# A change to a kernel

A Trainium2 kernel in Tile. Each change is traced through the code before it is run; then its result is given, and at the end why.

## The inputs

From the reference program:

~~~python
D_MODEL = 1024
BATCH = 1
SEQ = 1024
DEPTH = 1
MEM_LEN = 256
M_HEADS = 4
M_DQK = 128
M_DV = 256
CHUNK = 128
CONV_K = 4
D_HEADS = 8
D_HD = 64
D_DV = 2 * D_HD
Q_BLOCK = 128
C_HEADS = 4
C_DQK = 128
C_DV = 256
D_FF = 4 * D_MODEL
N_BRANCH = 3
EPS = 1e-6
M_QK_W = M_HEADS * M_DQK
M_V_W = M_HEADS * M_DV
D_Q_W = D_HEADS * 2 * D_HD
D_V_W = D_HEADS * D_DV
C_Q_W = C_HEADS * C_DQK
C_V_W = C_HEADS * C_DV
IN_SPLIT_SIZES = (M_QK_W, M_QK_W, M_V_W, M_HEADS, M_HEADS, M_V_W, D_Q_W, D_Q_W, D_V_W, C_Q_W)
IN_COLS = sum(IN_SPLIT_SIZES)
kernel_name = 'hybrid_mlstm_diffattn_memxattn_block'
_drawn_inputs = setup_inputs
def setup_inputs(seed: int = 0) -> dict:
    key = jax.random.key(seed)
    ks = iter(jax.random.split(key, 40))
    def nrm(shape, scale):
        return scale * jax.random.normal(next(ks), shape, jnp.float32)
    def gain(shape):
        return 1.0 + nrm(shape, 0.02)
    L = DEPTH
    return {
        'x': nrm((BATCH, SEQ, D_MODEL), 1.0),
        'mem': nrm((BATCH, MEM_LEN, D_MODEL), 1.0),
        'norm_mix_g': gain((L, D_MODEL)),
        'w_in': nrm((L, D_MODEL, IN_COLS), D_MODEL ** -0.5),
        'b_igate': nrm((L, M_HEADS), 0.1),
        'b_fgate': jnp.linspace(3.0, 6.0, M_HEADS, dtype=jnp.float32)[None, :] + nrm((L, M_HEADS), 0.1),
        'conv_w': nrm((L, CONV_K, 2 * M_QK_W), CONV_K ** -0.5),
        'conv_b': nrm((L, 2 * M_QK_W), 0.02),
        'm_norm_g': gain((L, M_V_W)),
        'dq_norm_g': gain((L, D_HD)),
        'dk_norm_g': gain((L, D_HD)),
        'lam_q1': nrm((L, D_HD), 0.1),
        'lam_k1': nrm((L, D_HD), 0.1),
        'lam_q2': nrm((L, D_HD), 0.1),
        'lam_k2': nrm((L, D_HD), 0.1),
        'subln_g': gain((L, D_DV)),
        'cq_norm_g': gain((L, C_DQK)),
        'ck_norm_g': gain((L, C_DQK)),
        'mem_norm_g': gain((L, D_MODEL)),
        'w_mem_kv': nrm((L, D_MODEL, C_Q_W + C_V_W), D_MODEL ** -0.5),
        'w_gate': nrm((L, D_MODEL, N_BRANCH * D_MODEL), D_MODEL ** -0.5),
        'b_gate': nrm((L, N_BRANCH * D_MODEL), 0.02),
        'w_proj_m': nrm((L, M_V_W, D_MODEL), M_V_W ** -0.5),
        'w_proj_d': nrm((L, D_V_W, D_MODEL), D_V_W ** -0.5),
        'w_proj_c': nrm((L, C_V_W, D_MODEL), C_V_W ** -0.5),
        'w_out': nrm((L, D_MODEL, D_MODEL), D_MODEL ** -0.5),
        'norm_mlp_g': gain((L, D_MODEL)),
        'w_up': nrm((L, D_MODEL, D_FF), D_MODEL ** -0.5),
        'w_down': nrm((L, D_FF, D_MODEL), D_FF ** -0.5),
    }
def setup_inputs(seed=0):
    import zlib
    import numpy as np
    out = dict(_drawn_inputs(seed))
    spreads = {}
    factors = {'norm_mix_g': 2.979,
     'b_igate': 64.0,
     'conv_b': 61.391,
     'm_norm_g': 46.861,
     'dq_norm_g': 6.212,
     'dk_norm_g': 6.11,
     'lam_k2': 3.673,
     'subln_g': 34.201,
     'cq_norm_g': 8.0,
     'ck_norm_g': 8.0,
     'mem_norm_g': 8.0,
     'b_gate': 8.0,
     'norm_mlp_g': 8.98}
    for name, (base, spread) in spreads.items():
        noise = np.random.default_rng([zlib.crc32(name.encode()), seed]).standard_normal(out[name].shape)
        drawn = base * np.exp(spread * noise) if base else spread * noise
        out[name] = __import__('jax').numpy.asarray(drawn.astype(out[name].dtype))
    for name, factor in factors.items():
        out[name] = (out[name] * factor).astype(out[name].dtype)
    return out
~~~

## The kernel

This version passes the check below. Parts that the changes do not touch are left out, as marked.

~~~python
import math
from contextlib import ExitStack, contextmanager
import numpy as np
import concourse.bass as bass
import concourse.tile as tile
from concourse import mybir
from concourse.masks import make_identity
F32 = mybir.dt.float32
F32R = mybir.dt.float32r
AF = mybir.ActivationFunctionType
ALU = mybir.AluOpType
AX = mybir.AxisListType
PSUM = bass.MemoryType.PSUM
P = 128
D = 1024
S = 1024
NT = 8
NK = 8
EPS = 1e-6
# ... lines 20 to 28 left out
    def tile(self, shape, dt, tag, name):
        return self.pools[int(tag[-1])].tile(shape, dt, tag=tag, name=name)
# ... lines 31 to 33 left out
    def tile(self, *a, **k):
        self.i += 1
        return self.pools[self.i % len(self.pools)].tile(*a, **k)
# ... lines 37 to 44 left out
class Layer:
    def __init__(self, tc, a, out):
        self.tc, self.nc, self.a, self.out = tc, tc.nc, a, out
        self.V, self.A = tc.nc.vector, tc.nc.scalar
        self.n = 0
    def name(self, s):
        self.n += 1
        return f"{s}_{self.n}"
# ... lines 53 to 72 left out
    def split(self, hi, lo, src, scale=None):
# ... lines 74 to 77 left out
        else:
            nc.scalar.activation(hi, src, AF.Copy, scale=scale)
            nc.vector.scalar_tensor_tensor(out=lo, in0=src, scalar=scale, in1=f32(hi), op0=ALU.mult, op1=ALU.subtract)
# ... lines 81 to 91 left out
    def rsqrt_mean(self, r, ss, width, n):
        g = self.nc.gpsimd
        g.tensor_scalar(r, ss, 1.0 / width, EPS, op0=ALU.mult, op1=ALU.add)
        g.tensor_tensor(out=r, in0=r, in1=self.mhalf[:, 0:n], op=ALU.pow)
# ... lines 96 to 137 left out
    def consts(self, tmp):
# ... lines 139 to 141 left out
        self.mhalf = cp.tile([P, 32], F32, name="mhalf")
        nc.gpsimd.memset(self.mhalf, -0.5)
# ... lines 144 to 159 left out
        nc.vector.scalar_tensor_tensor(
            out=d[:, 33:34], in0=v[:, R_CQ : R_CQ + 1], scalar=128.0**-0.5, in1=v[:, R_CK : R_CK + 1],
            op0=ALU.mult, op1=ALU.mult,
        )
        self.gc = d[:, 33:34]
        nc.vector.scalar_tensor_tensor(
            out=d[:, 34:35], in0=v[:, R_DQ : R_DQ + 1], scalar=64.0**-0.5, in1=v[:, R_DK : R_DK + 1],
            op0=ALU.mult, op1=ALU.mult,
# ... lines 168 to 180 left out
    def norm_rows(self, src, r1, scr):
        nc = self.nc
        nc.scalar.activation(scr, src, AF.Square, accum_out=r1)
        self.rsqrt_mean(r1, r1, D, 1)
        nc.vector.tensor_scalar_mul(src, src, r1)
    def mem_kv(self, pool, tmp, xs):
# ... lines 187 to 201 left out
        self.mv = pool.tile([P, 2, 2, D], F32R, name="mv")
# ... lines 203 to 210 left out
        for t in range(2):
# ... lines 212 to 214 left out
            scr = tmp.tile([P, D], F32, tag="sq", name=self.name("scr"))
# ... lines 216 to 218 left out
            self.rsqrt_mean(r4, r4, 128, 4)
            for h in range(4):
                nc.vector.tensor_scalar_mul(kr[:, h * P : (h + 1) * P], kr[:, h * P : (h + 1) * P], r4[:, h : h + 1])
            pt = self.tp_tile()
            for h in range(4):
                nc.tensor.transpose(pt[:, h * P : (h + 1) * P], kr[:, h * P : (h + 1) * P], self.ident)
            p4 = pt.rearrange("p (h t) -> p h t", h=4)
# ... lines 226 to 233 left out
    def phase_x(self, kv, tmp):
        nc, a = self.nc, self.a
        def load(src, tag):
            x = tmp.tile([P, D], F32, tag=tag, name=self.name(tag))
            nc.sync.dma_start(x, src)
            return x
        def norm(x):
            r = tmp.tile([P, 1], F32, tag="r1", name=self.name("r1"))
            scr = tmp.tile([P, D], F32, tag="sq", name=self.name("scr"))
# ... lines 243 to 248 left out
        xs = [load(a["x"][t * P : (t + 1) * P, :], "xk") for t in range(NT)]
# ... lines 250 to 267 left out
    def branch_c(self, pool):
        nc, a = self.nc, self.a
        V = nc.vector
# ... lines 271 to 273 left out
        def stream():
            for t in range(NT):
# ... lines 276 to 287 left out
                self.rsqrt_mean(r4, r4, 128, 4)
# ... lines 289 to 293 left out
        def turn(t):
            pt = self.tp_tile()
            for h in range(4):
                self.transpose(pt[:, h * P : (h + 1) * P], Q[t][0][:, h * P : (h + 1) * P])
            qT = pool.tile([P, 2, 512], F32R, tag="cqT", name=self.name("cqT"))
            self.split(qT[:, 0], qT[:, 1], pt, self.gc)
            Q[t].append(qT)
        def scores(t):
# ... lines 302 to 310 left out
            V.scalar_tensor_tensor(out=mx[:, 4:8], in0=mx[:, 0:4], scalar=-1.0, in1=r4, op0=ALU.mult, op1=ALU.mult)
            pe = pool.tile([P, D], F32, tag="cpe", name=self.name("cpe"))
# ... lines 313 to 323 left out
        def ptr(hf, h, j):
            pt = self.tp_tile()
            for i in range(4):
                c = h * 256 + j * P
                self.transpose(pt[:, i * P : (i + 1) * P], pr[hf * 4 + i][:, c : c + P])
            t = pool.tile([P, 2, 512], F32R, tag="cpT", name=self.name("cpT"))
            self.split(t[:, 0], t[:, 1], pt)
# ... lines 331 to 346 left out
        add = lambda p, f, *x: items.append((p, lambda: f(*x)))
        for t in range(NT):
# ... lines 349 to 413 left out
    def m_gates(self, pool, gi, gf):
        nc = self.nc
        V = nc.vector
# ... lines 417 to 431 left out
        V.tensor_scalar(s, w, 1.0 / 15, 1.0 / 13, op0=ALU.mult, op1=ALU.add)
# ... lines 433 to 435 left out
        V.scalar_tensor_tensor(out=s, in0=s, scalar=2.0, in1=u, op0=ALU.mult, op1=ALU.mult)
        V.scalar_tensor_tensor(out=s, in0=f_, scalar=0.0, in1=s, op0=ALU.min, op1=ALU.subtract)
        V.memset(z, 0.0)
        V.tensor_tensor_scan(b, s, z, 0.0, op0=ALU.add, op1=ALU.add)
        V.tensor_sub(aa, i_, b)
        V.tensor_tensor_scan(ca, aa, aa, NEG, op0=ALU.max, op1=ALU.max)
# ... lines 442 to 484 left out
    def branch_m(self, pool, gp, tail):
        nc, a = self.nc, self.a
        V, G = nc.vector, nc.gpsimd
# ... lines 488 to 497 left out
        wqk, wv, wo = ({} for _ in range(3))
# ... lines 499 to 539 left out
        def conv(hd, hf, j, ps):
# ... lines 541 to 551 left out
            V.tensor_scalar(
                c, x[:, 3:515], cw(3), self.vec[:, R_CB + ft : R_CB + ft + 1], op0=ALU.mult, op1=ALU.add
            )
            for q in range(3):
                V.scalar_tensor_tensor(out=c, in0=x[:, q : q + 512], scalar=cw(q), in1=c, op0=ALU.mult, op1=ALU.add)
            th = pool.tile([P, 512], F32, tag="cth", name=self.name("cth"))
            nc.scalar.activation(th, c, AF.Tanh, scale=0.5)
            V.scalar_tensor_tensor(out=c, in0=th, scalar=1.0, in1=c, op0=ALU.add, op1=ALU.mult)
# ... lines 560 to 578 left out
        def krows(hd, hf):
            h = H[hd, hf]
            k_ = h["cv"][1]
            pt = self.tp_tile()
            for i in range(4):
                self.transpose(pt[:, i * P : (i + 1) * P], k_[:, i * P : (i + 1) * P])
            ks = pool.tile([P, 2, 512], F32R, tag="ks", name=self.name("ks"))
            for i in range(4):
                s = slice(i * P, (i + 1) * P)
                r = W + hf * 16 + hd + i * 4
                self.split(ks[:, 0, s], ks[:, 1, s], pt[:, s], self.gcol[:, r : r + 1])
# ... lines 590 to 606 left out
        def scores(hd, hf):
            h = H[hd, hf]
            qh, kh, ngb = h[0], h[1], h["ngb"]
            st = self.tp_tile()
            for i in range(4):
                s = slice(i * P, (i + 1) * P)
                self.mm3(st[:, s], (kh[:, 0, s], kh[:, 1, s]), (qh[:, 0, s], qh[:, 1, s]), True, True)
            V.tensor_mul(ngb, ngb, st)
# ... lines 615 to 617 left out
        def chunk(hd, hf, i):
# ... lines 619 to 629 left out
            C, Ch = H.get("C"), H.get("Ch")
            if t < NT - 1:
# ... lines 632 to 635 left out
            if t < NT - 1:
# ... lines 637 to 639 left out
                else:
                    V.scalar_tensor_tensor(
                        out=Cn, in0=C, scalar=self.decay[:, r : r + 1], in1=up, op0=ALU.mult, op1=ALU.add
# ... lines 643 to 653 left out
            if i == 3:
                self.rsqrt_mean(ss[:, 4:8], ss[:, 0:4], 256, 4)
        def final(hd, hf, m):
# ... lines 657 to 664 left out
            pt = self.tp_tile()
            for i in range(4):
                self.transpose(pt[:, i * P : (i + 1) * P], hS[:, i, m * P : (m + 1) * P])
            V.scalar_tensor_tensor(out=tho, in0=tho, scalar=1.0, in1=pt, op0=ALU.add, op1=ALU.mult)
# ... lines 669 to 677 left out
        def stream():
            for t in range(NT):
# ... lines 680 to 701 left out
        add = lambda p, f, *x: items.append((p, lambda: f(*x)))
# ... lines 703 to 723 left out
        for n in range(8):
# ... lines 725 to 727 left out
            kt, st, ch, fi = (9, 2, 14, 34) if n == 0 else (-2, 2, 7, 33) if n == 1 else (-16, -8, 3, 29)
            if n >= 1:
                add(e + kt - 6, inter, hd, hf)
                add(e + st - 4, decays, hd, hf)
            else:
                add(e + 9, inter, hd, hf)
                add(e + 9, decays, hd, hf)
                st = 10
            add(e + kt, krows, hd, hf)
            add(e + st, scores, hd, hf)
# ... lines 738 to 764 left out
    def d_gemm(self, pool, kv):
        nc = self.nc
        V, A = self.V, self.A
        self.after, self.prep = [], []
        def turns(raws, rr, vh):
# ... lines 770 to 772 left out
            def turn(c):
                pt = self.other_tile()
                for i in range(4):
                    self.transpose(pt[:, i * P : (i + 1) * P], raws[i][:, c].rearrange("p a d -> p (a d)"))
                return pt
            def q_(c):
                lo = slice(64 - c * 64, 128 - c * 64)
                pt = turn(c)
                A.activation(qT[:, c], pt, AF.Copy, scale=self.gd)
                V.scalar_tensor_tensor(
                    out=qT[lo, c], in0=pt[lo], scalar=self.gd[lo], in1=f32(qT[lo, c]), op0=ALU.mult, op1=ALU.subtract
# ... lines 784 to 788 left out
            def k_(c):
                pt = turn(2 + c)
                A.copy(kd[:, c], pt)
                V.tensor_sub(kl[:, c], pt, f32(kd[:, c]))
# ... lines 793 to 795 left out
            return [(lambda: q_(0), none), (lambda: q_(1), scale), (lambda: k_(0), none), (lambda: k_(1), none)]
        def evict(ps, i, raws, vh, rr):
# ... lines 798 to 805 left out
            def rest():
                V.tensor_reduce(rr[:, i], scr.rearrange("p (a d) -> p a d", a=4), axis=AX.X, op=ALU.add)
                if i == 3:
                    rl = rr.rearrange("p a b -> p (a b)")
                    self.rsqrt_mean(rl, rl, 64, 16)
# ... lines 811 to 826 left out
    def branch_d(self, pool, dw):
        nc = self.nc
        self.pinned = True
        V, A = self.V, self.A = InOrder(self.tc, nc.vector), InOrder(self.tc, nc.scalar)
# ... lines 831 to 841 left out
        def ahead(tile):
            for _ in range((1, 1, 1, 1, 1, 1, 0, 2)[tile % 8]):
# ... lines 844 to 846 left out
                elif len(self.dw.get(7, ())) == NK:
# ... lines 848 to 852 left out
        def scores(s, c):
# ... lines 854 to 857 left out
            if c == 0:
                info[s] = [
                    [pool.tile([P, D], F32, tag=f"dpe{q}", name=self.name("dpe")) for q in range(2)],
# ... lines 861 to 864 left out
            q_ = qT[:, c, i * P : (i + 1) * P]
            for h2 in range(hf + 1):
                w_ = 512 if h2 < hf else (i + 1) * P
                o = sc[:, h2 * 512 : h2 * 512 + w_]
                self.mm(o, q_, kv[hd * 2 + h2][1][:, c, 0:w_], start=True, stop=False)
                self.mm(o, q_, kv[hd * 2 + h2][2][:, c, 0:w_], start=False, stop=True)
            V.tensor_tensor_reduce(
                out=sc[:, 0:n], in0=sc[:, 0:n], in1=self.tmask[:, D - n : D], scale=1.0, scalar=-3.0e38,
                op0=ALU.add, op1=ALU.max, accum_out=t8[:, c : c + 1],
            )
            V.scalar_tensor_tensor(
                out=t8[:, 2 + c : 3 + c], in0=t8[:, c : c + 1], scalar=-1.0, in1=rr[:, i, c : c + 1],
                op0=ALU.mult, op1=ALU.mult,
# ... lines 878 to 884 left out
        def combine(s):
# ... lines 886 to 888 left out
            V.scalar_tensor_tensor(
                out=t8[:, 7:8], in0=t8[:, 7:8], scalar=t8[:, 4:5], in1=self.nlam, op0=ALU.mult, op1=ALU.mult
            )
            V.scalar_tensor_tensor(
                out=pe[0][:, 0:n], in0=pe[1][:, 0:n], scalar=t8[:, 7:8], in1=pe[0][:, 0:n], op0=ALU.mult, op1=ALU.add
            )
        def turn(s, h2):
            hf, i = divmod(s % 8, 4)
            nb = 4 if h2 < hf else i + 1
            pt = self.tp_tile()
            for j in range(nb):
                c0 = (h2 * 4 + j) * P
                self.transpose(pt[:, j * P : (j + 1) * P], info[s][0][0][:, c0 : c0 + P])
# ... lines 902 to 904 left out
            return (
                lambda: A.copy(aT[:, 0, 0:n], pt[:, 0:n]),
                lambda: V.tensor_sub(aT[:, 1, 0:n], pt[:, 0:n], f32(aT[:, 0, 0:n])),
            )
        def values(s):
# ... lines 910 to 928 left out
            V.scalar_tensor_tensor(
                out=o[:, i], in0=po[:, 128:256], scalar=t8[:, 6:7], in1=o[:, i], op0=ALU.mult, op1=ALU.add
            )
        def norm(hh, part):
            o = oS[hh]
            if part == 0:
# ... lines 935 to 937 left out
            if part == 1:
                so = pool.tile([P, 4], F32, tag="dso", name=self.name("dso"))
                V.tensor_reduce(so, sums[hh].rearrange("p (a d) -> p a d", a=4), axis=AX.X, op=ALU.add)
                self.rsqrt_mean(so, so, 128, 4)
                sums[hh] = so
            if part == 2:
                V.tensor_mul(o, o, sums[hh].unsqueeze(2).broadcast_to([P, 4, P]))
            if part == 3:
                pt = self.tp_tile()
                for i in range(4):
                    self.transpose(pt[:, i * P : (i + 1) * P], o[:, i])
                y = pool.tile([P, 512], F32, tag="y", name=self.name("yd"))
                A.activation(y, pt, AF.Copy, scale=self.gsub)
# ... lines 951 to 1013 left out
        self.V, self.A = nc.vector, nc.scalar
# ... lines 1015 to 1022 left out
    def mlp(self, one, gl, sp, rb, ssq, E):
        tc, nc, a = self.tc, self.nc, self.a
        V0, S0, A0, G0 = nc.vector, nc.sync, nc.scalar, nc.gpsimd
        V, S, A, G = (InOrder(tc, e) for e in (V0, S0, A0, G0))
        half = lambda d, f, hf: d[f, :, hf * 512 : (hf + 1) * 512]
        one_ = lambda n: E(name=n, bufs=1)
        xo2, xo3, acc0, wop1, xtp, xrp, xo0, xo1, wr0, wr1, wop2, top, wop3, ev, wr3, wr2 = (
            one_(n)
            for n in (
                "xo2", "xo3", "acc0", "wop1", "xtp", "xrp", "xo0", "xo1", "wr0", "wr1", "wop2", "top", "wop3", "ev",
                "wr3", "wr2",
            )
        )
        slots = (xo0, xo1, xo2, xo3)
        wrp, wop = Ring([wr0, wr1, wr2, wr3]), Ring([wop1, wop2, wop3])
        self.pinned = True
        mv = self.mm
        ups = [(0, (0, 1)), (1, (0, 1, 2, 3)), (0, (2, 3))] + [(u, (0, 1, 2, 3)) for u in range(2, 16)]
        srcs = [a["wup"][u][:, kp] for u, kps in ups for kp in kps]
        nup = len(srcs)
        srcs += [a["wdown"][g][:, q] for g, qs in self.PASSES for q in qs]
        raws, W = [], []
        def raw(S=S):
            n = len(raws)
            if n < len(srcs):
                r = wrp.tile([P, 8, P], F32, tag="wraw", name=self.name("wraw"))
                S.dma_start(r[:, 0:4], srcs[n])
                raws.append(r)
        def wsum(n, G=G):
            if n < len(srcs):
                r = raws[n]
                G.tensor_add(r[:, 4], r[:, 0], r[:, 3])
                G.tensor_sub(r[:, 5], r[:, 4], r[:, 1])
                G.tensor_sub(r[:, 6], r[:, 1], r[:, 0])
                G.tensor_sub(r[:, 7], r[:, 2], r[:, 5])
        def wsp(A=A, V=V):
            m = len(W)
            if m < len(srcs):
                wo = wop.tile([P, 7, 2, P], F32R, tag="wo", name=self.name("wo"))
                split(wo[:, :, 0], wo[:, :, 1], raws[m][:, 1:8], A, V)
                W.append(wo)
        def split(hi, lo, src, A=A, V=V):
            A.copy(hi, src)
            V.tensor_sub(lo, src, f32(hi))
        def sums(b, V=V, G=G):
            t = xtp.tile([P, 4, 512], F32, tag="xt", name=self.name("xts"))
            G.tensor_sub(t[:, 2], b[:, 2], b[:, 0])
            V.tensor_sub(t[:, 0], b[:, 0], b[:, 1])
            V.tensor_sub(t[:, 1], b[:, 2], t[:, 0])
            V.tensor_sub(t[:, 3], b[:, 3], t[:, 1])
            return t
        X = {}
        def up_x(kp, A=A, V=V, G=G):
            b = xrp.tile([P, 4, 512], F32, tag="xr", name=self.name("xr"))
            S0.dma_start(
                b.rearrange("p (k h) n -> p k (h n)", k=2), self.h2d[2 * kp : 2 * kp + 2].rearrange("k p n -> p k n")
            )
            xo = slots[kp].tile([P, 7, 2, 512], F32R, tag="xo", name=self.name("xo"))
            X[-1, kp] = [(xo[:, j, 0], xo[:, j, 1]) for j in range(7)]
            t = sums(b, V, G)
            return (
                lambda: split(xo[:, 0:3, 0], xo[:, 0:3, 1], b[:, 1:4], A, V),
                lambda: split(xo[:, 3:7, 0], xo[:, 3:7, 1], t, A, V),
            )
        parts = {}
        def down_load(q):
            if q == 0:
                pools = [(gl[0], "gl", 0, 1), (gl[1], "gl", 1, 1), (sp, "ssq", 2, 1), (top, "top", 3, 4)]
            else:
                pools = [(slots[(q - 1) % 4], "xo", 0, 7)]
            parts[q] = []
            for p_, tag, i, n in pools:
                t = p_.tile([P, n, 2, 512], F32R, tag=tag, name=self.name("xd"))
                for c0 in range(0, n, 4):
                    c1 = min(c0 + 4, n)
                    S.dma_start(f32(t[:, c0:c1, 1]), self.rd[q, :, i + c0 : i + c1])
                parts[q] += [t[:, c0 : min(c0 + 2, n)] for c0 in range(0, n, 2)]
            X[1, q] = [(t[:, j, 0], t[:, j, 1]) for t in parts[q] for j in range(t.shape[1])]
        def down_split(q):
            t = parts[q].pop(0)
            split(t[:, :, 0], t[:, :, 1], f32(t[:, :, 1]))
        todo = {}
        def at(n, f):
            todo.setdefault(n, []).append(f)
        n0 = {}
        m = nup
        for g, qs in self.PASSES:
            for q in qs:
                n0.setdefault(q, []).append(m)
                m += 1
        at(nup - 20, lambda: down_load(0))
# ... lines 1114 to 1123 stand in the diff
        def combine(ms, psum):
            m1, m2, m6, m7, m4, m5, m3 = ms
            u2, c11, u3, c21 = m1, m2, m7, m4
            if psum:
                u2, c11, u3, c21 = (tl(n) for n in ("u2", "c11", "u3", "c21"))
                A.copy(u2, m1)
            V.tensor_add(c11, u2, m2)
            V.tensor_add(u2, u2, m6)
            V.tensor_add(u3, u2, m7)
            V.tensor_add(c21, u3, m4)
            yield u2, c11, u3, c21
            V.tensor_add(u3, u3, m5)
            V.tensor_add(u2, u2, m5)
# ... lines 1137 to 1151 stand in the diff
            S.dma_start(self.rd[u, :, 3:7], hid.pop(u))
        tt = top.tile([P, 2704], F32, tag="top", name="pt_dg")
        dg = tt[:, 1536:2560].rearrange("p (t n) -> p t n", t=NT)
        ones = tt[:, 2560:2688]
        G0.memset(ones, 1.0)
        st = tt[:, 2688 : 2688 + NT]
        def rstd():
            bank = yield
            ps = self.pw.tile([P, 512], F32, tag=bank, name=self.name("px"))
            for t in range(NT):
                self.mm(ps[:, t : t + 1], ssq[:, t * P : (t + 1) * P], ones[:, 0:1], start=True, stop=True)
            V.tensor_copy(st, ps[:, 0:NT])
            self.rsqrt_mean(st, st, D, NT)
            bank = yield
            for t in range(NT):
                V.tensor_scalar_mul(dg[:, t], self.ident, st[:, t : t + 1])
            for hf in range(2):
                bank = yield
                ps = self.pw.tile([P, 512], F32, tag=bank, name=self.name("px"))
                for i in range(4):
                    self.mm(ps[:, i * P : (i + 1) * P], ones, dg[:, hf * 4 + i], start=True, stop=True)
                A.copy(rb[:, hf * 512 : (hf + 1) * 512], ps)
            yield
        rs = rstd()
        next(rs)
        un = (A0, V0, G0)
        for m in range(3):
            raw(S0)
            wsum(m, G0)
            if m < 2:
                wsp(A0, V0)
        for kp in range(2):
            for f in up_x(kp, *un):
                f()
        raw(S0)
        wsum(3, G0)
        raw(S0)
        late = list(up_x(2, *un))
        for i in range(2):
            at(i, lambda: late.pop(0)())
        at(2, lambda: late.extend(up_x(3)))
        for i in range(2):
# ... lines 1194 to 1203 stand in the diff
                if f:
                    S.dma_start(f, x)
        def acc_tiles(g):
            if g == 0:
                t = [acc0.tile([P, 512], F32, name=f"acc{i}") for i in range(8)]
                accs["x"] = t.pop()
            if g == 1:
                t = [tl(n) for n in ("u2", "c11", "u3", "c21")]
                r = one.tile([P, D], F32, tag="rb2", name="acc_rb")
                t += [r[:, 0:512], r[:, 512:], accs["x"]]
            if g == 2:
                x = xrp.tile([P, 4, 512], F32, tag="xr", name="acc_xr")
                y = xtp.tile([P, 4, 512], F32, tag="xt", name="acc_xt")
                t = [y[:, i] for i in range(4)] + [x[:, i] for i in range(3)]
            if g == 3:
                t = []
                for p_, tag in ((gl[0], "gl"), (gl[1], "gl"), (sp, "ssq")):
                    x = p_.tile([P, 2, 512], F32, tag=tag, name=self.name("acc_y"))
                    t += [x[:, 0], x[:, 1]]
                t.append(top.tile([P, 512], F32, tag="top", name="acc_t"))
            accs[g] = t
            for j, f, hf in ((1, 0, 1), (6, 0, 0), (4, 1, 1), (5, 1, 0)):
                S.dma_start(t[j], half(self.x1d, 2 * g + f, hf))
        runs = [(u, kps, -1) for u, kps in ups] + [(g, qs, 1) for g, qs in self.PASSES]
        last = len(runs) - 1
        n = -1
        seen = {}
        for r, (u, kps, ph) in enumerate(runs):
            bank = lambda j: f"p{(7 * r + j + 4) % 8}"
            ps = [self.pw.tile([P, 512], F32, tag=bank(j), name=self.name(f"p{j}")) for j in range(7)]
            for run in (kps[0:1], kps[1:2], kps[2:4]) if r == last else [(q,) for q in kps]:
                n += len(run)
                for j, (l, x) in enumerate(self.PROD):
# ... lines 1237 to 1253 stand in the diff
                    part = [tt[:, i * 512 : (i + 1) * 512] for i in range(3)] + [
                        g_.tile([P, 512], F32, tag="gl", name=self.name("pt")) for g_ in gl
                    ]
                    q_ = sp.tile([P, D], F32, tag="ssq", name="pt5")
                    part += [q_[:, 0:512], q_[:, 512:]]
                    for t, m in zip(part, ps):
                        A.copy(t, m)
                elif r == 2:
                    for t, m in zip(part, ps):
                        V.tensor_add(t, t, m)
                    h = combine(part, False)
                    c0 = []
                    at(n + 1, lambda h=h: c0.extend(next(h)))
                    at(n + 2, lambda h=h: next(h))
                    at(n + 3, lambda: squares(0, c0))
                    at(n + 4, lambda: sums_up(0))
                    at(n + 5, lambda: store(0))
                else:
# ... lines 1272 to 1284 stand in the diff
            g = u
            seen[g] = seen.get(g, 0) + 1
            a1, a2, a6, a7, a4, a5, a3 = A_ = accs[g]
            add = V.tensor_add
# ... lines 1289 to 1301 stand in the diff
            if r == last:
                m1, m2, m6, m7, m4, m5, m3 = ps
                A.copy(a1, m1)
                add(a2, a2, m2)
                add(a2, a2, a1)
                o(0, 1, a2)
                add(a1, a1, m6)
                add(a6, a6, a1)
                add(a1, a1, m7)
                add(a4, a4, a1)
                add(a4, a4, m4)
                o(1, 1, a4)
                add(a7, a7, a1)
                add(a7, a7, m5)
                o(1, 0, a7)
                add(a6, a6, m5)
                add(a6, a6, m3)
                o(0, 0, a6)
            elif fin or (g == 3 and seen[g] == 3):
                o = lambda f, hf: half(self.out, 2 * g + f, hf) if fin else None
                ends += [
                    (o(0, 1), a2, a1), (None, a6, a1), (None, a7, a6), (o(1, 1), a4, a7), (o(1, 0), a7, a5),
                    (None, a6, a5), (o(0, 0), a6, a3),
                ]
        assert not todo and not ends, todo
        self.pinned = False
    def k_tiles(self, pool, rawp, src):
        out = []
        for k in range(NK):
            raw = rawp.tile([P, D], F32, tag="kraw", name=self.name("kraw"))
            self.nc.sync.dma_start(raw, src[k])
            t = pool.tile([P, 2, D], F32R, tag="kt", name=self.name("kt"))
            self.split(t[:, 0], t[:, 1], raw)
            out.append(t)
        return out
    def group(self, w, x, use, outer):
        q4 = [(m, hf) for m in range(2) for hf in range(2)]
        def step(ps, m, hf, k):
            c = slice(m * P, (m + 1) * P)
            self.mm3(ps, (w[k][0][:, c], w[k][1][:, c]), (x(k, 0, hf), x(k, 1, hf)), k == 0, k == NK - 1)
        if outer:
            ps = [self.mm_tile() for _ in q4]
            for k in range(NK):
                for p, (m, hf) in zip(ps, q4):
                    step(p, m, hf, k)
            for p, (m, hf) in zip(ps, q4):
                use(m, hf, p)
        else:
            for m, hf in q4:
                p = self.mm_tile()
                for k in range(NK):
                    step(p, m, hf, k)
                use(m, hf, p)
    def tail(self):
        tc, nc, a = self.tc, self.nc, self.a
        V, G = nc.vector, nc.gpsimd
        half = lambda d, f, hf: d[f, :, hf * 512 : (hf + 1) * 512]
        cut = lambda t, i, hf: t[:, i, hf * 512 : (hf + 1) * 512]
        def fetch(d, f, hf):
            t = self.gl.tile([P, 512], F32, tag="gl", name=self.name("gl"))
            nc.sync.dma_start(t, half(d, f, hf))
            return t
        c9 = ExitStack()
        with ExitStack() as c0:
            E = lambda *x, **k: c0.enter_context(tc.tile_pool(*x, **k))
            one = E(name="tone", bufs=1)
            rb = one.tile([P, D], F32, tag="rb2", name="rb2")
            sp = E(name="ssq", bufs=1)
            ssq = sp.tile([P, D], F32, tag="ssq", name="ssq")
            gl = [E(name=f"gl{i}", bufs=1) for i in range(2)]
            self.gl = Ring(gl)
            with ExitStack() as c1:
                E = lambda *x, **k: c1.enter_context(tc.tile_pool(*x, **k))
                self.pmm, self.kmm, self.nmm = Banks(E, "pmm2"), 8, 3
                if True:
                    mtp = E(name="mtp", bufs=1)
                    mlp = E(name="mlp", bufs=16)
                    op = E(name="op", bufs=2)
                    hole = E(name="hole", bufs=1).tile([P, 7 * 256], F32, name="hole")
                    V.memset(hole[:, 0:1], 0.0)
# ... lines 1382 to 1387 left out
                    for bi, b in enumerate((2, 0, 1)):
                        ys = self.k_tiles(ysp, rawp, self.yd[b])
                        for g in range(4):
                            def merge(m, hf, ps):
# ... lines 1392 to 1396 left out
                                V.scalar_tensor_tensor(out=o, in0=t, scalar=1.0, in1=ps, op0=ALU.add, op1=ALU.mult)
                                if bi == 1:
                                    G.tensor_add(mg[ft, hf], mg[ft, hf], t)
# ... lines 1400 to 1405 left out
                    for g in range(4):
                        def res(m, hf, ps):
# ... lines 1408 to 1410 left out
                            V.scalar_tensor_tensor(out=x, in0=ps, scalar=0.5, in1=x, op0=ALU.mult, op1=ALU.add)
                            nc.sync.dma_start(half(self.x1d, f, hf), x)
                            if f == 0:
                                nc.scalar.activation(ssq[:, s], x, AF.Square)
                            else:
                                q = op.tile([P, 512], F32, tag="sq", name=self.name("sq"))
                                nc.scalar.activation(q, x, AF.Square)
                                G.tensor_add(ssq[:, s], ssq[:, s], q)
# ... lines 1419 to 1424 left out
            self.mlp(one, gl, sp, rb, ssq, lambda *x, **k: c9.enter_context(tc.tile_pool(*x, **k)))
            c9.close()
    def run(self):
        tc, nc = self.tc, self.nc
        with ExitStack() as ctx:
            E = lambda *x, **k: ctx.enter_context(tc.tile_pool(*x, **k))
# ... lines 1431 to 1446 left out
            self.yd = [dt(f"y{b}", (8, P, D)) for b in range(3)]
            self.gdr = dt("gates", (24, P, D))
            self.x1d = dt("x1_d", (8, P, D))
            self.h2d = dt("h2_d", (8, P, D))
            self.rd = dt("r_d", (16, P, 7, 512))
            with ExitStack() as c1:
# ... lines 1453 to 1458 left out
                with ExitStack() as c2:
# ... lines 1460 to 1463 left out
                    with tc.tile_pool(name="ptmp", bufs=1) as tmp0, tc.tile_pool(name="ptmp2", bufs=2) as tmp, tc.tile_pool(name="ptmp8", bufs=8) as tmp8:
                        class T:
                            def tile(_, shape, dt, tag, name):
                                p = tmp8 if tag == "xk" else tmp if tag in ("mx", "sq", "r1", "r4") else tmp0
                                return p.tile(shape, dt, tag=tag, name=name)
                        self.phase_x(kv, T())
                    self.gates = self.gate_steps((1, 1, 1, 3, 6))
                    with tc.tile_pool(name="pc", bufs=2) as pc, tc.tile_pool(name="pc1", bufs=1) as pc1, tc.tile_pool(name="pc3", bufs=3) as pc3, tc.tile_pool(name="pc4", bufs=6) as pc4, tc.tile_pool(name="wpc", bufs=8) as self.gwp, tc.tile_pool(name="rpc", bufs=2) as self.grp:
                        class T2:
                            def tile(_, shape, dt, tag, name):
                                p = {"cpe": pc4, "cpT": pc3, "cscr": pc1, "gt": pc1, "cqT": pc1}.get(tag, pc)
                                return p.tile(shape, dt, tag=tag, name=name)
# ... lines 1476 to 1479 left out
                        def tile(_, shape, dt, tag, name):
                            p = pm3 if tag == "pre" else pm if tag in ("tho", "cv", "Ch", "C", "hss", "den") else pm1
                            return p.tile(shape, dt, tag=tag, name=name)
                    self.gpool, self.gwp, self.grp = T3(), self.wp, self.rp
                    self.branch_m(T3(), gm, 1)
                with self.rings(("rpg", 2), ("ptm", 1), ("wpg", 14)) as (self.rp, ptm, self.wp):
# ... lines 1486 to 1493 left out
                    with tc.tile_pool(name="pd", bufs=2) as pd, tc.tile_pool(name="pd3", bufs=3) as pd3, tc.tile_pool(name="pdm", bufs=1) as pdm, tc.tile_pool(name="pd5", bufs=7) as pd5, tc.tile_pool(name="pdv", bufs=5) as pdv, tc.tile_pool(name="pdv2", bufs=17) as pdv2, tc.tile_pool(name="pd4", bufs=4) as pd4:
                        self.tmask = ptm.tile([P, D], F32, name="tmask")
                        nc.gpsimd.memset(self.tmask, 0.0)
                        nc.gpsimd.affine_select(
                            out=self.tmask[:, D - P : D], in_=self.tmask[:, D - P : D], pattern=[[-1, P]],
# ... lines 1499 to 1501 left out
                            def tile(_, shape, dt, tag, name):
                                tag = "dscr2" if tag == "gt" else tag
                                p = pd5 if tag == "draw" else pdv if tag == "drr" else pdv2 if tag == "dv" else pd4 if tag in ("dk", "dkl") else pdm if tag == "dpe1" else pd3 if tag in ("daT", "dst") else pdm if tag in ("dscr", "dscr2", "y") else pd
                                return p.tile(shape, dt, tag=tag, name=name)
# ... lines 1506 to 1551 left out
def kernel(**inputs):
# ... lines 1553 to 1565 left out
    return np.ascontiguousarray(r.results[0]["out_0"].reshape(D, S).T).reshape(1, S, D)
~~~

## The check

Each version is built for the chip and then run in the instruction-level simulator with its race detector on. The run must end, and the outputs must be finite and agree with the reference within bounds. A version can fail by a data race, a semaphore race, a deadlock, NaN or inf, wrong values, a read of memory that it has not written, or a refusal by the build. The simulator fills memory that was never written with NaN and refuses most reads of bytes that still belong to an earlier tile. Tile gives a tile its slot at its first write; tiles of one tag take their slots in the order in which the code first writes them, while other ready work may be reordered; a deadlock over slots is found when the kernel is built.

## Change 1, to the kernel above

~~~diff
--- before.py
+++ after.py
@@ -1114,10 +1114,10 @@
         for i in (15, 15, 14, 11, 10):
             at(nup - i, lambda: down_split(0))
         for q in range(1, 16):
-            at(nup - 5 + q if q < 5 else n0[q - 4][-1], lambda q=q: down_load(q))
+            at(nup + (-4, -3, 2, 5)[q - 1] if q < 5 else n0[q - 4][-1], lambda q=q: down_load(q))
             for i in (3, 2, 2, 2) if q == 1 else (4, 3, 2, 2):
                 at(n0[q][0] - i, lambda q=q: down_split(q))
-        for g, i in ((0, -8), (1, 1), (2, 4), (3, 8)):
+        for g, i in ((0, -24), (1, 1), (2, 4), (3, 7)):
             at(nup + i, lambda g=g: acc_tiles(g))
         def tl(n):
             return ev.tile([P, 512], F32, tag=n, name=self.name(n))
@@ -1137,15 +1137,20 @@
             V.tensor_add(u2, u2, m3)
             yield None
         hid = {}
-        def squares(u, cs):
-            b = hid[u] = xrp.tile([P, 4, 512], F32, tag="xr", name=self.name("rq"))
-            for i in (1, 3, 2, 0):
+        def relu(cs, ii):
+            for i in ii:
                 hf = i % 2
                 V.scalar_tensor_tensor(
                     out=cs[i], in0=cs[i], scalar=0.0, in1=rb[:, hf * 512 : (hf + 1) * 512], op0=ALU.max, op1=ALU.mult
                 )
+        def sq(u, cs):
+            b = hid[u] = xrp.tile([P, 4, 512], F32, tag="xr", name=self.name("rq"))
+            for i in (1, 3, 2, 0):
                 A.activation(b[:, i], cs[i], AF.Square)
             A.dma_start(self.rd[u, :, 0:3], b[:, 1:4])
+        def squares(u, cs):
+            relu(cs, (1, 3, 2, 0))
+            sq(u, cs)
         def sums_up(u, V=V):
             hid[u] = sums(hid[u], V)
         def store(u):
@@ -1194,10 +1199,7 @@
             at(2 + i, lambda: late.pop(0)())
         accs, ends = {}, []
         def fold(n):
-            if n >= nup + 57:
-                k = n - nup - 54 + (n >= nup + 60) - (n == nup + 58)
-            else:
-                k = 2
+            k = {57: 3, 58: 3, 59: 3, 60: 1, 61: 20}.get(n - nup, 2)
             for _ in range(min(k, len(ends))):
                 f, x, y = ends.pop(0)
                 V.tensor_add(x, x, y)
@@ -1237,17 +1239,20 @@
                     for i, q in enumerate(run):
                         w = W[n - len(run) + 1 + i]
                         self.mm3(ps[j], (w[:, l, 0], w[:, l, 1]), X[ph, q][x], q == kps[0], q == kps[-1])
-                    if (r, q, j) in ((0, 1, 1), (1, 1, 6), (1, 2, 6), (1, 3, 3)):
+                    if (r, q, j) in ((1, 1, 0), (1, 2, 0), (1, 2, 5), (1, 3, 1)):
                         rs.send(bank(7))
                 for i in range(len(run)):
                     m = n - len(run) + 1 + i
                     wsp()
                     raw()
                     wsum(m + 4)
+                if n == nup + 60:
+                    fold(n)
+                    wsp()
                 if run[-1] != kps[-1]:
                     for f in todo.pop(n, []):
                         f()
-                    if n > nup:
+                    if n > nup and n != nup + 60:
                         fold(n)
             if ph < 0:
                 if r == 0:
@@ -1272,13 +1277,18 @@
                     h = combine(ps, True)
                     cs = next(h)
                     next(h)
-                    k = 1 if r in (1, 3) or u == 15 else 0
-                    if k:
+                    k = 1 if r in (1, 3) else 0
+                    if r == 1:
+                        at(n + 1, lambda cs=cs: relu(cs, (1, 3, 2, 0)))
+                        at(n + 2, lambda u=u, cs=cs: sq(u, cs))
+                    elif k:
                         at(n + 1, lambda u=u, cs=cs: squares(u, cs))
+                    elif u < 15:
+                        squares(u, cs)
                     else:
-                        squares(u, cs)
-                    at(n + 1 + k, lambda u=u: sums_up(u, G if u == 15 else V))
-                    at(n + 2 + k, lambda u=u: store(u))
+                        k = 2
+                    at(n + 1 + k, lambda u=u: sums_up(u))
+                    at(n + (2 if u == 15 else 1) + 1 + (k if u < 15 else 0), lambda u=u: store(u))
                 for f in todo.pop(n, []):
                     f()
                 continue
@@ -1289,13 +1299,17 @@
             o = lambda f, hf, t: S.dma_start(half(self.out, 2 * g + f, hf), t)
             fin = seen[g] == (5, 5, 5, 4)[g]
             if r < last:
-                if seen[g] == 1:
-                    V.tensor_sub(a3, a3, a5)
                 for j in range(7):
+                    if seen[g] == 1 and j == 4:
+                        V.tensor_sub(a3, a3, a5)
                     if seen[g] == 1 and j in (0, 2, 3):
                         A.copy(A_[j], ps[j])
                     else:
                         add(A_[j], A_[j], ps[j])
+                    if n == nup + 1 and j in (1, 5):
+                        relu(cs, (1, 3) if j == 1 else (2, 0))
+                if n == nup + 1:
+                    sq(15, cs)
             for f in todo.pop(n, []):
                 f()
             fold(n)
~~~

### Trace

1. Hunks in order.
- Loads: `down_load(q)` for q=1..4 moves from nup-4, -3, -2, -1 to nup-4, -3, +2, +5 (pools xo0..xo3). `acc_tiles(0)` moves to nup-24 and `acc_tiles(3)` to nup+7.
- `squares` is cut into `relu` (u2/c11/u3/c21 tiles, `rb`) and `sq` (tag xr, DRAM `rd`).
- `fold`: a table of counts over the `ends` list.
- `rs.send` points: (0,1,1),(1,1,6),(1,2,6),(1,3,3) become (1,1,0),(1,2,0),(1,2,5),(1,3,1). This touches one PSUM bank per send, `ssq`, `st`, `dg`, `rb`.
- - The `fold` at nup+60 moves up, and an extra `wsp` follows it.
- Up-run scheduling for r==1 and u==15.
- Down-run end: the subtraction into a3 moves, and `relu`/`sq` are called at nup+1.

2. Step numbers. `ups` holds 2+4+2+14·4 = 64 entries, so nup=64. Run 0 is n=0,1; run 1 (u=1) is n=2..5; run 2 is n=6,7; u=15 is r=16 with n=60..63. The definition of `PASSES` is left out. The counts (5,5,5,4), the old times of `acc_tiles` and the last run's kps fit first passes of 2, 2, 2 and 4 entries, but that is an inference, not printed.

3. Loads. The last up read of slot 2 is at n=62 and of slot 3 at n=63, so loading q=3 at 66 and q=4 at 69 comes after them. On the inferred passes both loads precede their splits. `acc_tiles(3)` at 71 follows the last use of q=0 in the code, and the run of g=3 ends later. `acc_tiles(0)` at 40 writes a pool of its own, `acc0`, from `x1d`, which `tail` finished writing before `mlp`. Nothing printed is broken here, subject to `PASSES`.

4. u==15. At n=63 `cs=next(h)` and `next(h)` run and `squares` does not. `k=2` gives `sums_up(15)` at 66 and `store(15)` at 63+2+1=66, appended in that order. `relu` and `sq` run at n=65, if a run ends there. They stand before `todo.pop(65)`, where `acc_tiles(1)` reclaims u2/c11/u3/c21 and rb2. `cs` still names the tiles of u=15, since no later up run rebinds it. The order holds.

5. The moved subtraction. `A_` is a1,a2,a6,a7,a4,a5,a3, so j==4 is a4, and a5 (j=5) and a3 (j=6) are not yet added to. The value is unchanged.

6. Tail of the pipeline. Step n makes W[n+2]; step 124 makes W[126] and the extra `wsp()` makes W[127], in the ring slot of W[124], whose matmuls have just been written in code. raws[127] was summed by `wsum(127)` at step 123. Folds: at +61 the count 20 empties `ends` before the last run overwrites a1.

7. The sends. Generator `rstd`: `next(rs)` stops at the first `bank = yield`. Send 1 runs `self.mm(ps[:, t : t + 1], ssq[:, t * P : (t + 1) * P], ones[:, 0:1], ...)`, then the copy to `st` and the rsqrt. Send 2 does the `dg` multiplies. Sends 3 and 4 do the two halves of `rb`. Four sends remain four, in order. `rb` is complete at n=5, j=1, before `relu` of u=1, which is registered at n=5 for n=6. The values of `rb` are thus timely in code order.

8. Which bank does send 1 use now? It was r=0: bank(7)=p(11%8)=p3, which run 0 (p4,p5,p6,p7,p0,p1,p2) does not hold. It is now r=1: p(18%8)=p2. Run 1 holds p3,p4,p5,p6,p7,p0,p1, so p2 is free of run 1, but it was run 0's j=6 bank. The new `px` tile therefore needs run 0's `ps[6]` released, and that is read by `A.copy(t, m)` at the end of run 0.

9. Is `ssq` still alive at n=3? In `tail`, `sp = E(name="ssq", bufs=1)` and `ssq = sp.tile([P, D], F32, tag="ssq", name="ssq")`: one slot. At the end of run 0 (n=1), `q_ = sp.tile([P, D], F32, tag="ssq", name="pt5")`, `part += [q_[:, 0:512], q_[:, 512:]]`, and `A.copy(t, m)` writes parts 5 and 6 there. In the old code send 1 came at (0,1,1), before that write, so all readers of `ssq` preceded the tile that replaces it. Now the reader is at (1,1,0), n=3, after the first write of `pt5`.

10. Follow the waits.
- `pt5` obtains its slot at its first write, the copy of run 0's ps[5], and only once `ssq` is released. A tile's release depends on all its accessors, including send 1's eight matmuls.
- Those matmuls write `px` in p2. Tiles of that tag are first written in code order, so `px` waits for the release of run 0's `ps[6]`.
- `ps[6]` is released by the copy of `ps[6]` into `q_[:, 512:]`, which is part of `pt5` and needs its slot.

So pt5's slot waits on send 1, send 1 on p2, p2 on the copy into pt5, and that copy on pt5's slot. The cycle is made of slot and data dependencies, not of queue order, so reordering other ready work does not open it.

11. Could a second slot or another `ssq` break it? `bufs=1` for `sp`; `ssq` is passed into `mlp` as that same tile; the other claimants of the tag in `mlp` (`down_load(0)`, `acc_tiles(3)`) come much later. The p-tags are left out as to bufs, but eight tags of one 2 KiB-wide tile fill the eight PSUM banks, as the Trainium skill's PSUM page counts them, so each tag has one slot.

12. Even without the bank link, `A` is InOrder and the copies at run 0's end precede later work; the bank link alone already closes the cycle. The other places leave at most a dependence on the unseen `PASSES`, which would matter only after this. The forecast is that the slot allocator finds the cycle around `ssq`/`pt5` and bank p2 on every schedule, when the kernel is built.

Verdict before the run: it deadlocks (chance of passing: 4 in 100).

### Result

The version deadlocked.

~~~text
DeadlockException: Deadlock detected!
Tile pt5_15676 (needed by I-15682, InstTensorCopy from kernel.py::43) is waiting for a slot of tag 'ssq' of pool 'ssq' (bufs=1); all of that tag's slots are held by ssq_13054.
Tile wo_2492_15766 (needed by I-15767, InstTensorCopy from kernel.py::43) is waiting for a slot of tag 'wo' of pool 'wop3' (bufs=1); all of that tag's slots are held by wo_2473_15633.
Tile wraw_2496_15815 (needed by I-15816, InstDMACopy from kernel.py::43) is waiting for a slot of tag 'wraw' of pool 'wr1' (bufs=1); all of that tag's slots are held by wraw_2474_15636.
Tile p6_2485_15692 (needed by I-15711, InstMatmult from kernel.py::59) is waiting for a slot of tag 'p1' of pool 'pw1' (bufs=1); all of that tag's slots are held by p5_2471_15610.
If the tiles on a line above must be live at the same time, raise bufs= for their tag or give some of them another tag.
  line 1577, in kernel: with tile.TileContext(nc) as tc:
~~~

## Trying a fix

Steps 9 and 10 found this: `pt5_15676` waits for tag 'ssq' of pool 'ssq' (bufs=1), held by `ssq_13054`, whose reader is send 1, moved to `(1, 1, 0)`. The wo, wraw and p6 lines are waits behind it. Send 1 must precede the write of `pt5`.

~~~diff
--- before.py
+++ after.py
@@ -1240,5 +1240,5 @@
                         w = W[n - len(run) + 1 + i]
                         self.mm3(ps[j], (w[:, l, 0], w[:, l, 1]), X[ph, q][x], q == kps[0], q == kps[-1])
-                    if (r, q, j) in ((1, 1, 0), (1, 2, 0), (1, 2, 5), (1, 3, 1)):
+                    if (r, q, j) in ((0, 1, 1), (1, 2, 0), (1, 2, 5), (1, 3, 1)):
                         rs.send(bank(7))
                 for i in range(len(run)):
~~~

Send 1 now reads `ssq` in run 0, before `pt5` is written, and takes bank p3, which run 0 leaves free and run 1 takes afterwards. The three later sends keep the change's places; halves of `rb` use p2 once run 0's last product is copied out. Four sends remain, and `rb` is still complete before `relu`. The residual risk is the rest of the schedule, which the deadlock hid: the call at nup+1 and the late loads rest on the unprinted `PASSES`. Chance of passing: 86 in 100.

The patched version passed the check.

The pass confirms that send 1 in run 0 ends the deadlock and that the change's other timings satisfy the check; the patched version was not run on a chip. It does not prove hunks one by one. The patch cures the fault and gives up only the delay of send 1; the other three sends keep their new places. `(0, 1, 6)` would also stand before the write of `pt5`, in the same free bank, but was not tried.

## Why change 1 failed

The check's statement gives the first part of the rule: a tile gets its slot at its first write. With one slot, that write has to wait for the release of the tile that holds it, and the release waits for all that access that tile. A reader that itself waits on that write closes a ring. Before the change, send 1 stood inside run 0, in a bank that run 0 does not hold, so it waited on none of run 0's closing copies.

On a chip. The build stops while the instructions are being ordered, so no program exists and nothing reaches a chip.

The trace in hindsight. The forecast was right, and the cause was found. Steps 9 and 10 decided it, and they hold.

One remark in step 1 is wrong: not each send touches a PSUM bank, since send 2 only does the `dg` multiplies and makes no `px` tile. Step 10 closes the ring through `px` and p2, which the arithmetic supports. The message lists p1 instead, with run 1's `p6` behind run 0's `p5`, a link that the trace did not see. `self.mm` is left out, so it is only likely that send 1 is also held behind that matmul in the tensor engine's order. If it is, the `p6` line closes the ring a second time and is not only a wait behind `pt5`, as the try reads it.

The message settles step 11's doubt for the one bank tag that it names: `p1` of pool `pw1` has bufs=1. The pass lengths in step 2, and the times that steps 3, 4 and 6 take from them, rest on a guessed `PASSES`. Step 12's remark on InOrder copies rests on a class not printed, and an order among ScalarE instructions does not by itself make send 1's matmuls wait. The patched version keeps the change's later schedule, so the deadlock hid no second fault that this check finds.

To carry over. When a read of a tile is moved later, look for a later tile that needs the same slot and is first written before the new place. Then check whether the moved reader waits on that write in any way: through the slot of a tile that it writes, through its inputs, or through an instruction that must run before it.
